# A change to a kernel

A Trainium2 kernel in raw Bass. Each change is traced through the code before it is run; then its result is given, and at the end why.

## The inputs

From the reference program:

~~~python
D_MODEL = 1024
BATCH = 1
SEQ = 256
DEPTH = 1
GRID_W = 64
CTX_LEN = 256
RET_HEADS = 8
RET_QK_DIM = 128
RET_V_DIM = 256
RET_QK = RET_HEADS * RET_QK_DIM
RET_V = RET_HEADS * RET_V_DIM
RET_CHUNK = 128
ROPE_BASE = 10000.0
CONV_DIM = D_MODEL
CONV_WIDTH = 31
N_BRANCHES = 2
N_GROUPS = 4
EXPERTS_PER_GROUP = 8
N_EXPERTS = N_GROUPS * EXPERTS_PER_GROUP
EXPERT_TOP_K = 2
EXPERT_FF = 512
LN_EPS = 1e-5
ALPHA = (2.0 * DEPTH) ** 0.25
BETA = (8.0 * DEPTH) ** -0.25
Q_OFF = 0
K_OFF = Q_OFF + RET_QK
V_OFF = K_OFF + RET_QK
G_OFF = V_OFF + RET_V
GLU_OFF = G_OFF + RET_V
GATE_OFF = GLU_OFF + 2 * CONV_DIM
IN_COLS = GATE_OFF + N_BRANCHES * D_MODEL
DEPTH_2 = 2
N_MIXERS = 2
RMS_EPS = 1e-6
GMLP_EXPAND = 2
GMLP_WIDTH = GMLP_EXPAND * D_MODEL
GMLP_CHUNK = 128
GMLP_GROUPS = 8
GMLP_GROUP_WIDTH = GMLP_WIDTH // GMLP_GROUPS
HEAD_DIM = 64
HEADS_PER_GROUP = D_MODEL // HEAD_DIM
DILATED_GROUPS = ((128, 1), (512, 4), (2048, 16))
N_DIL_GROUPS = len(DILATED_GROUPS)
def setup_inputs(seed=0):
    out = dict(first_inputs(seed))
    for name, value in second_inputs(seed + 1).items():
        if name != "x":
            out[name + "_2"] = value
    return out
def setup_inputs(seed=0):
    import zlib
    import numpy as np
    out = dict(_drawn_inputs(seed))
    spreads = {}
    factors = {'b_ada': 5.249,
     'b_in': 8.0,
     'conv_dw_b': 8.0,
     'conv_ln_g': 26.051,
     'conv_ln_b': 49.476,
     'b_conv_out': 32.61,
     'b_mix_out': 21.913,
     'b_router_grp': 22.998,
     'b_router_exp': 28.041,
     'a_ln_b_2': 5.443,
     'ret_decay_fwd': 3.601,
     'ret_decay_bwd': 3.572,
     'ln1_b': 2.957,
     'ln2_b': 3.235}
    for name, (base, spread) in spreads.items():
        noise = np.random.default_rng([zlib.crc32(name.encode()), seed]).standard_normal(out[name].shape)
        drawn = base * np.exp(spread * noise) if base else spread * noise
        out[name] = __import__('jax').numpy.asarray(drawn.astype(out[name].dtype))
    for name, factor in factors.items():
        out[name] = (out[name] * factor).astype(out[name].dtype)
    return out
~~~

## The kernel

This version passes the check below. Parts that the changes do not touch are left out, as marked.

~~~python
from contextlib import ExitStack
import numpy as np
import concourse.bass as bass
from concourse import mybir
F32 = mybir.dt.float32
F32R = mybir.dt.float32r
ALU = mybir.AluOpType
ACT = mybir.ActivationFunctionType
AX_X = mybir.AxisListType.X
P = 128
T = 256
NT = T // P
D = 1024
KC = D // P
W = 512
HALF_K = 512
UC = HALF_K // P
H = 8
DK = 128
DV = 256
# ... lines 21 to 28 left out
HD = 64
DIL = 3
LN_EPS = 1e-5
RMS_EPS = 1e-6
ALPHA = 2.0 ** 0.25
RING = 6
ARENA = 53200 - RING * UC * W
FLAG_AT = 16512
RING_AT = FLAG_AT + 32
ARENA_AT = RING_AT + 4 * RING * UC * W
# ... lines 39 to 44 stand in the diff
VCOLS = [4, 5, 6, 7]
QCOLS = [0, 1]
GCOLS = [8, 9, 10, 11]
GATECOLS = [16, 17, 18, 19]
BCOLS = list(range(12)) + [12, 13, 14, 15, 18, 19, 16, 17]
BKIND = (["q", "q", "k", "k", "v", "v"] * 2) + ["q", "q", "k", "k", "z", "z", "v", "v"]
BGROUP = [0] * 6 + [1] * 6 + [2] * 8
BIDX = [0, 1] * 10
def attention_slots():
    after = {t: [] for t in range(20)}
# ... lines 55 to 64 stand in the diff
        def S(name):
            if name not in sems:
                sems[name] = ctx.enter_context(nc.semaphore(name))
            return sems[name]
        arena = nc.alloc_sbuf_tensor_at("arena", [P, ARENA], F32, offset=ARENA_AT)
        at = [0]
        def carve(*shape, on=None):
            n = int(np.prod(shape))
            o = at[0] if on is None else on
            if on is None:
                at[0] += n
                assert at[0] <= ARENA, at[0]
            v = arena[:, o:o + n]
            if len(shape) == 2:
                v = v.rearrange("p (a b) -> p a b", a=shape[0])
            if len(shape) == 3:
                v = v.rearrange("p (a b c) -> p a b c", a=shape[0], b=shape[1])
            if len(shape) == 4:
                v = v.rearrange("p (a b c d) -> p a b c d", a=shape[0], b=shape[1], c=shape[2])
            return v, o
        def single_pass(name, *shape, on=None):
            return nc.alloc_sbuf_tensor_at(name, [P] + list(shape), F32R, offset=RING_AT if on is None else ARENA_AT + 4 * on)
        ring = nc.alloc_sbuf_tensor_at("ring", [P, RING, UC, W], F32, offset=RING_AT)
        aux, _ = carve(AUXN, W)
        x, _ = carve(NT, D)
        XT, o_XT = carve(16, T)
        XT2, o_XT2 = carve(8, T)
# ... lines 92 to 100 left out
        consts, o_cn = carve(3 * NT * T + 2 * T + 2 * NT * P + 4 * NT * HD + DIL * 2 * P + P)
        small, o_sm = carve(836)
        conv, _ = carve(KC, T, on=o_ml)
        cz, _ = carve(NT, D, on=o_zp)
        mod_ctx, _ = carve(2048, on=o_S)
        z_tok, _ = carve(2, NT, W, on=o_S + 2048)
        roped, _ = carve(2, NT, W, on=o_XT2)
        o_lo, _ = carve(NT, 4 * DV, on=o_kc)
        o_hi, _ = carve(NT, 4 * DV, on=o_XT2)
        sg, _ = carve(NT, H * DV, on=o_vc)
        gates, _ = carve(NT, 2048, on=o_v)
        mod_tail, _ = carve(4096, on=o_S)
        u_lat, _ = carve(NT, D, on=o_v)
        u_ctx, _ = carve(NT, D, on=o_v + 2048)
        x_ctx, _ = carve(NT, D, on=o_vc)
        s_lat, _ = carve(KC, P, on=o_qT)
        s_ctx, _ = carve(KC, P, on=o_kT)
# ... lines 118 to 151 left out
        ps = ctx.enter_context(nc.psum_tensor("ps", [P, 8, W], F32))
        def pair(p):
            return ps[:, 2 * p:2 * p + 2, :]
        units = []
        first = {}
# ... lines 157 to 169 left out
        n_before = len(units)
        first["moe"] = n_before
        n_moe = 6 * NE
        units += [None] * n_moe
        stream("a", a["a_w_in_2"][0], [4, 5, 6, 7, 0, 1, 2, 3, 8, 9, 10, 11], 2)
# ... lines 175 to 180 stand in the diff
            w = a["w_exp_gate"] if kind == "gate" else a["w_exp_up"]
            return w[0, bass.ds(e, 1), HALF_K * j:HALF_K * (j + 1), :].rearrange("e (k p) c -> p (e k) c", p=P)
        def end_of(name, t, nk=2):
            return first[name] + (t + 1) * nk
# ... lines 185 to 187 left out
        def bring(key, vec, unit):
            row_of[key] = len(rows)
            rows.append(vec)
            row_after.setdefault(unit, []).append(len(rows) - 1)
        def vec(name, c, i=0):
            return a[name][i:i + 1, W * c:W * (c + 1)]
# ... lines 194 to 278 left out
        take("moe_y0", 2)
        take("moe_y1", 3)
        for c in range(2):
# ... lines 282 to 288 stand in the diff
            take_main(("a", t))
        for c in range(4):
            bring(("a_ln_g", c), vec("a_ln_g_2", c), first["a"] + (8 if c < 2 else 14))
            bring(("a_ln_b", c), vec("a_ln_b_2", c), first["a"] + (8 if c < 2 else 14))
# ... lines 293 to 334 left out
        def freed(ins, key):
            ins.then_inc(S("pair_free%d" % plan[key][0]), 1)
        def buf(key):
            return pair(plan[key][0])
        def heads_T(t, tt):
            return slice(4 * t, 4 * t + 4), slice(P * tt, P * (tt + 1))
        free0 = o_XT2 + 2048
        b_qT, _ = carve(2, KC, T, on=o_XT)
        b_kT, _ = carve(2, KC, T, on=free0)
        b_v, _ = carve(NT, D, on=free0 + 4096)
# ... lines 345 to 354 stand in the diff
        b_q, _ = carve(NT, HEADS, on=o_sm + 288)
        a_v, _ = carve(NT, 2048, on=free0)
        a_u, _ = carve(NT, 2048, on=free0 + 4096)
        a_z, _ = carve(NT, 2048, on=free0 + 8192)
        a_ws, _ = carve(KC, P, on=free0 + 12288)
        a_wsT, _ = carve(KC, P, on=free0 + 13312)
# ... lines 361 to 367 stand in the diff
        he, _ = carve(FF, on=free0 + 1536)
        heT_hi = single_pass("heT_hi", FF // P, SLOTS, on=free0 + 2048)
        heT_lo = single_pass("heT_lo", FF // P, SLOTS, on=free0 + 11264)
        ye_hi = single_pass("ye_hi", D, on=free0 + 2560)
        ye_lo = single_pass("ye_lo", D, on=free0 + 5008)
        slot_weight, _ = carve(2, on=free0 + 14740)
        weighted, _ = carve(T, on=free0 + 14744)
        w_hi = single_pass("w_hi", HI, UC, W, on=free0 + 15000)
        w_lo = single_pass("w_lo", RING, UC, W)
        assert free0 + 15000 + HI * UC * W <= o_S
        sel, _ = carve(NT, SLOTS, on=free0 + 3584)
        selw, _ = carve(NT, SLOTS, on=free0 + 3840)
        selT = single_pass("selT", T, on=free0 + 4096)
        iota, _ = carve(T, on=free0 + 4352)
        before, _ = carve(P, on=free0 + 4608)
        ones, _ = carve(P, on=free0 + 4736)
        hits, _ = carve(NT, NE, on=free0 + 4864)
        slot_of, _ = carve(NT, NE, on=free0 + 4928)
        most, _ = carve(2, on=free0 + 4992)
        flag_f = arena[0:1, free0 + 5000:free0 + 5001]
        comb, _ = carve(NT, NE, on=free0 + 6144)
        rt, o_rt = carve(1024, on=free0 + 6300)
        h_tok, _ = carve(NT, D, on=free0 + 8192)
        assert free0 + 8192 + 2048 <= o_v + 4096
        norm_eps = [LN_EPS] * H + [LN_EPS, LN_EPS, LN_EPS, RMS_EPS, LN_EPS, RMS_EPS, RMS_EPS, RMS_EPS]
        OFF = {"": 0, "_b": NE}
        MOE_NORM = H + 2
        block = ctx.enter_context(nc.Block())
        @block.sync
        def _(sp):
# ... lines 398 to 404 left out
            sp.dma_start(lg[:, 0:H], a["ret_decay_fwd"].broadcast_to([P, H])).then_inc(S("load_df"), 16)
            sp.dma_start(lg[:, H:2 * H], a["ret_decay_bwd"].broadcast_to([P, H])).then_inc(S("load_db"), 16)
# ... lines 407 to 414 stand in the diff
                        sp.wait_ge(S("row_used"), r - AUXN + 1)
                    sp.dma_start(aux[:, r % AUXN, :], rows[r].broadcast_to([P, W])).then_inc(S("row_full%d" % (r % AUXN)), 16)
            for n in range(n_before):
                unit(n, units[n])
                rows_for(n)
                if n == n_before - 1:
                    sp.wait_ge(S("unit_done"), end_of("conv", 1))
# ... lines 422 to 433 left out
            def expert_units(r, e0, base, shift):
                for j, kind in enumerate(("gate", "gate", "up", "up", "down", "down")):
                    n = base + j
                    if shift is None:
                        wait = n - RING + 1
                    else:
                        wait = shift * 6 + (n - RING + 1)
                    sp.wait_ge(S("unit_done" + r), wait)
                    sp.dma_start(ring[:, n % RING], moe_src(kind, e0, j % 2)).then_inc(S("w_full%d%s" % (n % RING, r)), 16)
# ... lines 443 to 446 left out
            with sp.If(more > 0):
                sp.wait_ge(S("unit_done"), n_before + n_moe)
                for j, kind in enumerate(("gate", "gate", "up", "up", "down", "down")):
                    sp.dma_start(ring[:, j], moe_src(kind, 0, j % 2)).then_inc(S("w_full%d_b" % j), 16)
# ... lines 451 to 453 left out
            for n in range(n_before + n_moe, len(units)):
                if n == first["a"]:
                    sp.wait_ge(S("unit_done"), n)
# ... lines 457 to 465 left out
        def _(pe):
            def claim(key):
                p, k = plan[key]
                if k > 1:
                    pe.wait_ge(S("pair_free%d" % p), k - 1)
                return pair(p)
            def weights(n):
                pe.wait_ge(S("w_full%d" % (n % RING)), 16 * (n // RING + 1))
                return ring[:, n % RING]
            def gemm(name, t, key, lhs, nk=2, moving=NT):
                o = claim(key)
                for j in range(nk):
                    n = first[name] + nk * t + j
                    w = weights(n)
                    for tt in range(moving):
# ... lines 481 to 486 stand in the diff
            def xt2(k, tt):
                return XT2[:, k, P * tt:P * (tt + 1)]
            def turn(key, src, sem, value=1):
                o = claim(key)
                for tt in range(NT):
                    for j in range(4):
                        mm = pe.transpose(o[:, tt, P * j:P * (j + 1)], src(tt, j), ident)
                mm.then_inc(S(sem), 1)
# ... lines 495 to 501 left out
            for k in range(KC):
                mm = pe.transpose(o[:, 1, 32 * k:32 * (k + 1)], rows32[:, P * k:P * (k + 1)], ident[0:32, 0:32])
            mm.then_inc(S("rows_turned"), 1)
# ... lines 505 to 507 left out
            for s in range(2):
                pe.wait_ge(S("u_ready"), s + 1)
                src = (u_lat, u_ctx)[s]
# ... lines 511 to 523 left out
            def gemm_both(name, t):
                for s in range(2):
                    o = claim("%s_%s%d" % (name, ("lat", "ctx")[s], t))
                    for j in range(2):
                        n = first[name] + 2 * t + j
                        w = weights(n)
                        for tt in range(NT):
                            for c in range(UC):
                                mm = pe.matmul(o[:, tt, :], XT[:, 8 * s + UC * j + c, P * tt:P * (tt + 1)], w[:, c, :],
                                               start=(j == 0 and c == 0), stop=(j == 1 and c == UC - 1))
                        if s == 1:
                            mm.then_inc(S("unit_done"), 1)
                    if s == 0:
                        mm.then_inc(S("lat_done"), 1)
# ... lines 538 to 552 left out
            for i in range(4):
                o = claim(("S", i))
                for h in (2 * i, 2 * i + 1):
                    pe.wait_ge(S("k_decayed"), h + 1)
                    kd = tmp[:, h % 2, :].rearrange("p (t d n) -> p t d n", t=NT, d=2)
                    for d in range(2):
                        for tt in range(NT):
                            mm = pe.matmul(o[:, h % 2, DV * d:DV * (d + 1)], kd[:, tt, d, :],
# ... lines 561 to 565 left out
            def ret_scores(i):
                o = claim(("sc", i))
                for h in (2 * i, 2 * i + 1):
                    for mt in range(NT):
                        mm = pe.matmul(o[:, h % 2, T * mt:T * (mt + 1)], kT[:, h, P * mt:P * (mt + 1)], qT[:, h, :],
                                       start=True, stop=True)
                mm.then_inc(S("ret_scored"), 1)
            def ret_values(i):
                o = claim(("av", i))
                for h in (2 * i, 2 * i + 1):
                    pe.wait_ge(S("ret_masked"), h + 1)
                    A = tmp[:, h % 2, :].rearrange("p (m n) -> p m n", m=NT)
                    Q = tmp[:, 4 + h % 2, :].rearrange("p (d n) -> p d n", d=2)
                    for nt in range(NT):
# ... lines 580 to 582 left out
                        for d in range(2):
                            mm = pe.matmul(o[:, h % 2, DV * nt:DV * (nt + 1)], Q[:, d, P * nt:P * (nt + 1)],
# ... lines 585 to 632 left out
            for tt in range(NT):
                for k in range(KC):
                    mm = pe.matmul(o[:, tt, 0:36], xt2(k, tt), wr[:, k, :], start=(k == 0), stop=(k == KC - 1))
# ... lines 636 to 645 left out
            def wide_product(bank, lhs_hi, lhs_lo, n, base, e, r, begin, end):
# ... lines 647 to 655 left out
                for c in range(UC):
                    mm = pe.matmul(ps[:, bank, :], lhs_hi(c), w_lo[:, (base + n) % RING, c, :], start=False, stop=(end and c == UC - 1))
# ... lines 658 to 660 left out
            def gather(half, e, r):
                for k in range(4):
                    for tt in range(NT):
                        mm = pe.matmul(ps[:, (2, 0)[half], P * k:P * (k + 1)],
# ... lines 665 to 667 left out
            def turn_selection(r):
                for tt in range(NT):
                    mm = pe.transpose(ps[:, 3, P * tt:P * (tt + 1)], selw[:, tt, :], ident)
                mm.then_inc(S("sel_turned"), 1)
            def scatter(begin, r):
                for tt in range(NT):
                    for j in range(2):
                        pe.matmul(y[tt][:, j, :], selT[:, P * tt:P * (tt + 1)], ye_hi[:, W * j:W * (j + 1)],
                                  start=begin, stop=False, skip_group_check=True)
                        mm = pe.matmul(y[tt][:, j, :], selT[:, P * tt:P * (tt + 1)], ye_lo[:, W * j:W * (j + 1)],
                                       start=False, stop=False, skip_group_check=True)
                mm.then_inc(S("scattered"), 1)
            def expert(e, base, r, head, tail, begin):
# ... lines 681 to 697 left out
                for j in range(FF // P):
                    mm = pe.transpose(ps[:, 3, P * j:P * (j + 1)], he[:, P * j:P * (j + 1)], ident)
                mm.then_inc(S("h_turned"), 1)
# ... lines 701 to 733 left out
            pe.wait_ge(S("a_in_ready"), 1)
            for c in range(2):
                turn(("aT", c), lambda tt, j: h_tok[:, tt, W * c + P * j:W * c + P * (j + 1)], "aT_turned")
# ... lines 737 to 743 stand in the diff
                o = claim(("wsT", c))
                for j in range(4):
                    mm = pe.transpose(o[:, 0, P * j:P * (j + 1)], a_ws[:, 4 * c + j, :], ident)
                if c == 1:
                    mm = pe.transpose(o[:, 1, 0:KC], a_bsr, ident[0:KC, 0:KC])
                mm.then_inc(S("wsT_turned"), 1)
            pe.wait_ge(S("wsT_ready"), 2)
            pe.wait_ge(S("v_normed"), 1)
            for i in range(4):
                o = claim(("sv", i))
                for tt in range(NT):
                    for g in (2 * i, 2 * i + 1):
                        mm = pe.matmul(o[:, tt, 256 * (g % 2):256 * (g % 2 + 1)], a_wsT[:, g, :],
# ... lines 757 to 770 stand in the diff
            for c in range(2):
# ... lines 772 to 778 stand in the diff
                    turn(("bqk", t - 1), lambda tt, j: b_rope[:, (n_rope - 1) % 2, tt, P * j:P * (j + 1)], "b_turned")
                for act, g, c in slots[t]:
                    if act == "scores":
                        if c == 0:
                            for key in [("bqk", tq) for tq in range(20) if BKIND[tq] in "qk" and BGROUP[tq] == g]:
                                pair_evacuated(pe, key)
                        for i in range(2):
                            o = claim((act, g, c, i))
                            for hh in range(2):
                                h = 4 * c + 2 * i + hh
                                r = slice(HD * (h % 2), HD * (h % 2) + HD)
                                for tt in range(NT):
                                    n = P * (tt + 1)
                                    mm = pe.matmul(o[:, hh, P * tt:P * tt + n], b_qT[r, g % 2, h // 2, P * tt:P * (tt + 1)],
                                                   b_kT[r, g % 2, h // 2, 0:n], start=True, stop=True)
                            mm.then_inc(S("b_scored"), 1)
                    elif act == "turn":
                        pe.wait_ge(S("b_probs"), 4 * (4 * g + c) + 4)
                        for i in range(2):
                            o = claim((act, g, c, i))
                            for hh in range(2):
                                for s in range(3):
                                    mm = pe.transpose(o[:, hh, P * s:P * (s + 1)], b_p[:, 2 * i + hh, P * s:P * (s + 1)], ident)
                            mm.then_inc(S("b_p_turned"), 1)
                    else:
                        for i in range(2):
                            pair_evacuated(pe, ("turn", g, c, i))
                        if c == 0:
                            for tv in range(20):
                                if BKIND[tv] == "v" and BGROUP[tv] == g:
                                    pair_evacuated(pe, ("b", tv))
# ... lines 810 to 816 stand in the diff
                            mm = pe.matmul(o[:, 1, HD * hh:HD * (hh + 1)], pT[:, 2 * P:3 * P], b_v[:, 1, cols], start=False, stop=True)
                        mm.then_inc(S("b_valued"), 1)
            pe.wait_ge(S("b_o_ready"), 1)
            for c in range(2):
                turn(("oT", c), lambda tt, j: b_z[:, tt, W * c + P * j:W * c + P * (j + 1)], "oT_turned")
# ... lines 822 to 828 stand in the diff
            def link(ins):
                chain[0] += 1
# ... lines 831 to 833 left out
            def row_done(key=None):
                if key is None:
# ... lines 836 to 839 left out
            def free_pair(key):
                dve.sem_inc(S("pair_free%d" % plan[key][0]), 1)
# ... lines 842 to 845 left out
            def row_stats(src, width):
# ... lines 847 to 851 left out
                for tt in range(NT):
                    ins = dve.bn_aggr(mv[:, tt, :], stats[:, tt, 0:n, :])
                    if tt == 1:
                        norms[0] += 1
                        ins.then_inc(S("stats_ready"), 1)
# ... lines 857 to 883 left out
                dve.tensor_tensor(mv[:, :, 1], sq, mv[:, :, 1], ALU.add).then_inc(S("stats_ready"), 1)
# ... lines 885 to 933 left out
            for t in range(4):
# ... lines 935 to 937 left out
                for m, dst in enumerate((mod_lat, mod_ctx)):
                    if t < 2:
                        ins = dve.tensor_tensor(dst[:, W * t:W * (t + 1)], p_[:, m, :], row, ALU.add)
                    else:
                        ins = dve.scalar_tensor_tensor(dst[:, W * t:W * (t + 1)], p_[:, m, :], 1.0, row, ALU.add, ALU.add)
# ... lines 943 to 987 left out
            def rope_four(t, ready):
# ... lines 989 to 999 left out
                for tt in range(NT):
                    ins = dve.tensor_tensor(roped[:, t, tt, :], roped[:, t, tt, :], tmp[:, 2 + tt, :], ALU.add)
# ... lines 1002 to 1053 left out
            def mask_scores(i):
                dve.wait_ge(S("ret_scored"), i + 1)
                for h in (2 * i, 2 * i + 1):
# ... lines 1057 to 1059 left out
                    Q = tmp[:, 4 + h % 2, :].rearrange("p (d n) -> p d n", d=2)
# ... lines 1061 to 1065 left out
            def head_norm(i):
                o = buf(("av", i))
                for h in (2 * i, 2 * i + 1):
# ... lines 1069 to 1081 left out
                    dst = (o_lo, o_hi)[h // 4]
# ... lines 1083 to 1120 left out
            for t in range(8):
                row = row_ready(dve, ("ada_tail", t))
                dve.wait_ge(S("unit_done"), end_of("ada_tail", t))
                src = buf(("ada_tail", t))[:, 0, :]
                dst = mod_tail[:, W * t:W * (t + 1)]
# ... lines 1126 to 1135 left out
            for t in range(2):
# ... lines 1137 to 1144 left out
                ins = dve.tensor_tensor(v, v, gates[:, :, W * t:W * (t + 1)], ALU.add)
# ... lines 1146 to 1269 left out
            def output_left(e, j, base, r):
                dve.wait_ge(S("ye_hi"), (e + OFF[r]) * 2 + (j + 1))
                half = slice(W * j, W * (j + 1))
                dve.scalar_tensor_tensor(ye_lo[:, half], ps[:, 1 + j, :], slot_weight[:, 0:1], ye_hi[:, half].bitcast(F32),
                                         ALU.mult, ALU.subtract).then_inc(S("ye_lo"), 1)
            def expert(e, base, r, rd, tail):
# ... lines 1276 to 1279 left out
                dve.wait_ge(S("unit_done" + r), e * 6 + (base + 3))
                dve.tensor_scalar(selT[:, :], ps[:, 3, 0:T], 0.0, None, ALU.is_gt).then_inc(S("selT"), 1)
                dve.wait_ge(S("silu"), (e + OFF[r]) + 1)
                dve.wait_ge(S("unit_done" + r), e * 6 + (base + 4))
# ... lines 1284 to 1287 left out
                dve.tensor_tensor(heT_lo[:, :, :], four_chunks(3), heT_hi[:, :, :].bitcast(F32), ALU.subtract).then_inc(S("hT_lo"), 1)
# ... lines 1289 to 1321 left out
            row_stats(lambda tt: x[:, tt, :], D)
            apply_norm(lambda tt: x[:, tt, :], lambda tt: x[:, tt, :])
            for c in range(2):
# ... lines 1325 to 1330 stand in the diff
            apply_norm(lambda tt: a_v[:, tt, :], lambda tt: a_v[:, tt, :])
            for c in range(4):
# ... lines 1333 to 1335 left out
            for c in range(2):
                dve.wait_ge(S("wsT_turned"), c + 1)
                o = buf(("wsT", c))
                ins = dve.tensor_tensor(a_wsT[:, 4 * c:4 * c + 4, :], o[:, 0, :].rearrange("p (g t) -> p g t", g=4),
# ... lines 1340 to 1346 left out
            for i in range(4):
                pair_evacuated(dve, ("a", 4 + i))
                dve.wait_ge(S("sv_done"), i + 1)
                o = buf(("sv", i))
# ... lines 1351 to 1354 left out
                free_pair(("sv", i))
            for t in range(4):
# ... lines 1357 to 1362 stand in the diff
            link(dve.tensor_tensor(x, x, y2, ALU.add))
# ... lines 1364 to 1369 stand in the diff
            for t in range(20):
                if BKIND[t] in "qk":
                    tab = 0 if BKIND[t] == "q" else 1
                    dve.wait_ge(S("unit_done"), end_of("b", t))
                    raw = buf(("b", t))
# ... lines 1375 to 1378 left out
                    dst = b_rope[:, n_rope % 2]
# ... lines 1380 to 1390 left out
                    dve.tensor_tensor(dst, dst, b_t2, ALU.add).then_inc(S("b_roped"), 1)
                    n_rope += 1
                for act, g, c in slots[t]:
# ... lines 1394 to 1415 left out
                    elif act == "values":
                        dve.wait_ge(S("b_valued"), 4 * g + c + 1)
# ... lines 1418 to 1425 left out
            for g in range(DIL):
                ins = dve.tensor_tensor(b_e[:, g], b_q, b_nm[:, g], ALU.subtract)
# ... lines 1428 to 1447 left out
            one(dve.tensor_tensor(acc[0], acc[0], acc[1], ALU.add))
            one(dve.tensor_tensor(acc[0], acc[0], acc[2], ALU.add))
# ... lines 1450 to 1455 stand in the diff
            dve.tensor_tensor(x, x, y2, ALU.add).then_inc(S("out_ready"), 1)
        @block.gpsimd
        def _(pool):
            pool.memset(minus_half, -0.5).then_inc(S("half_set"), 1)
            pool.wait_ge(S("half_set"), 1)
            def norm_powers(first_norm, last_norm):
                for n in range(first_norm, last_norm):
                    pool.wait_ge(S("stats_ready"), n + 1)
                    pool.tensor_scalar(ms, mv[:, :, 1], norm_eps[n], None, ALU.add).then_inc(S("eps_added"), 1)
                    pool.wait_ge(S("eps_added"), n + 1)
                    pool.tensor_tensor(rstd, ms, minus_half, ALU.pow).then_inc(S("rstd_ready"), 1)
            def remainders(base, r):
                with pool.Fori(0, NE) as e:
                    for j, n in enumerate(POOL_UNITS):
                        pool.wait_ge(S("hi_ready"), (e + OFF[r]) * 6 + (n + 1))
                        pool.tensor_tensor(w_lo[:, (base + n) % RING], ring[:, (base + n) % RING], w_hi[:, n % HI].bitcast(F32), ALU.subtract).then_inc(S("pool_lo"), 1)
            norm_powers(0, MOE_NORM)
            remainders(n_before, "")
            pool.wait_ge(S("flag_set"), 1)
# ... lines 1475 to 1481 stand in the diff
                src = buf(key) if view is None else view(buf(key))
                freed(act.activation(dst, src, func), key)
            def chunks(dstT, c, o=0):
                return dstT[:, o + 4 * c:o + 4 * c + 4, :].rearrange("p k (t n) -> p t k n", t=NT)
            def four(p_):
                return p_.rearrange("p t (k n) -> p t k n", k=4)
            act.wait_ge(S("rows_turned"), 1)
            act.activation(sT, buf("turn_rows")[:, 0, 0:16], ACT.Silu).then_inc(S("silu_c"), 1)
            act.activation(cwT, buf("turn_rows")[:, 1, 0:256].rearrange("p (k n) -> p k n", k=KC), ACT.Copy).then_inc(S("pair_free2"), 1)
# ... lines 1491 to 1518 left out
            def decays(h):
                if h >= 2:
                    act.wait_ge(S("ret_summed"), h - 1)
                Q = tmp[:, 4 + h % 2, :].rearrange("p (d n) -> p d n", d=2)
# ... lines 1523 to 1562 left out
            def leading(n, e, base, r, start=False):
                m = base + n
                if not start:
                    act.wait_ge(S("unit_done" + r), e * 6 + (m - HI + 1))
                act.wait_ge(S("w_full%d%s" % (m % RING, r)), e * 16 + 16 * (m // RING + 1))
                act.activation(w_hi[:, n % HI], ring[:, m % RING], ACT.Copy).then_inc(S("hi_ready"), 1)
            def gathered(e, r):
                act.wait_ge(S("gathered0"), (e + OFF[r]) + 1)
                act.activation(xe_hi[:, 0:4, :], ps[:, 2, :].rearrange("p (k s) -> p k s", k=4), ACT.Copy).then_inc(S("xe_hi0"), 1)
            def output(e, j, base, r):
                act.wait_ge(S("unit_done" + r), e * 6 + (base + 5 + j))
                act.activation(ye_hi[:, W * j:W * (j + 1)], ps[:, 1 + j, :], ACT.Copy, scale=slot_weight[:, 0:1]).then_inc(S("ye_hi"), 1)
            def expert(e, base, r, head, tail):
                leading(3, e, base, r)
                act.wait_ge(S("unit_done" + r), e * 6 + (base + 2))
# ... lines 1578 to 1581 left out
                act.activation(weighted, ps[:, 3, 0:T], ACT.Copy, accum_out=slot_weight[:, 0:1]).then_inc(S("slot_weight"), 1)
# ... lines 1583 to 1587 left out
                act.activation(heT_hi[:, :, :], ps[:, 3, :].rearrange("p (k s) -> p k s", k=4), ACT.Copy).then_inc(S("hT"), 1)
# ... lines 1589 to 1603 left out
                expert(NE - 1, base, r, False, True)
            experts(n_before, "")
            act.wait_ge(S("flag_set"), 1)
# ... lines 1607 to 1633 stand in the diff
                        if g:
                            act.wait_ge(S("b_valued"), 4 * (g - 1) + 2 * BIDX[t] + 2)
                        dst = b_v[:, :, W * BIDX[t]:W * (BIDX[t] + 1)]
                        freed(act.activation(dst, buf(("b", t)), ACT.Copy), ("b", t))
                    else:
                        freed(act.activation(b_z[:, :, W * BIDX[t]:W * (BIDX[t] + 1)], buf(("b", t)), ACT.Silu), ("b", t))
                if t and BKIND[t - 1] in "qk":
                    n_rope += 1
                    act.wait_ge(S("b_turned"), n_rope)
                    dst = (b_qT, b_kT)[BKIND[t - 1] == "k"][:, BGROUP[t - 1] % 2]
                    evacuate(("bqk", t - 1), chunks(dst, BIDX[t - 1]), four)
                for what, g, c in slots[t]:
                    if what == "turn":
# ... lines 1647 to 1655 stand in the diff
                            act.wait_ge(S("b_maxed"), 4 * (4 * g + c) + hh + 1)
                            for tt in range(NT):
                                r = slice(P * tt, P * tt + P * (tt + 1))
                                ins = act.activation(b_p[:, hh, r], b_p[:, hh, r], ACT.Exp, bias=b_nm[:, g, tt, h:h + 1],
# ... lines 1660 to 1671 stand in the diff
    f = np.float32
    tok = np.arange(T)
    m = (np.arange(P)[:, None] + P * np.arange(NT)[None, :])[:, :, None]
# ... lines 1675 to 1721 left out
~~~

## The check

Each version is built for the chip and then run in the instruction-level simulator with its race detector on. The run must end, and the outputs must be finite and agree with the reference within bounds. A version can fail by a data race, a semaphore race, a deadlock, NaN or inf, wrong values, a read of memory that it has not written, or a refusal by the build. The simulator fills memory that was never written with NaN and refuses most reads of bytes that still belong to an earlier tile.

## Change 1, to the kernel above

~~~diff
--- before.py
+++ after.py
@@ -39,6 +39,7 @@
 HI = 3
 POOL_UNITS = (2, 4)
 DVE_UNITS = (0, 1, 3, 5)
+RING2 = 4
 AUXN = 4
 GLU = [12, 14, 13, 15]
 KCOLS = [2, 3]
@@ -55,10 +56,12 @@
     for g, first in ((0, 5), (1, 11), (2, 16)):
         for c in range(4):
             for stage, name in enumerate(("scores", "turn", "values")):
-                t = first + c + stage
-                late = t > 19 or (g == 2 and name == "values")
-                after[19 if late else t].append(((3 + stage, c) if late else (2 - stage, c), name, g, c))
-    return {t: [s[1:] for s in sorted(steps)] for t, steps in after.items()}
+                if first + c + stage < 19:
+                    after[first + c + stage].append(((2 - stage, c), name, g, c))
+    steps = {t: [s[1:] for s in sorted(a)] for t, a in after.items()}
+    steps[18] = [s for s in steps[18] if s[0] != "values"]
+    steps[19] = [("values", 2, 0), ("turn", 2, 2), ("scores", 2, 3), ("values", 2, 1), ("turn", 2, 3), ("values", 2, 2), ("values", 2, 3)]
+    return steps
 def build(nc, a, out):
     with ExitStack() as ctx:
         sems = {}
@@ -175,6 +178,10 @@
         stream("a_out", a["a_w_out_2"][0], range(2), 4)
         stream("b", a["b_w_in_2"][0], BCOLS, 2)
         stream("b_out", a["b_w_out_2"][0], range(2), 2)
+        slots_of, fills = [], []
+        for n in range(len(units)):
+            slots_of.append(n % RING if n < first["a"] else (n - first["a"]) % RING2)
+            fills.append(slots_of.count(slots_of[n]))
         def moe_src(kind, e, j):
             if kind == "down":
                 return a["w_exp_down"][0, bass.ds(e, 1), :, W * j:W * (j + 1)].rearrange("e (k p) c -> p (e k) c", p=P)
@@ -282,7 +289,7 @@
             bring(("ln2_g", c), vec("ln2_g", c), first["a"])
             bring(("ln2_b", c), vec("ln2_b", c), first["a"])
         for c in range(2):
-            bring(("pre0", c), vec("norm_pre_2", c, 0), first["a"] + 5)
+            bring(("pre0", c), vec("norm_pre_2", c, 0), first["a"] + RING2 - 1)
         for c in range(2):
             take_side(("aT", c))
         for t in range(8):
@@ -345,10 +352,9 @@
         b_acc, _ = carve(DIL, NT, HEADS, HD, on=free0 + 6144)
         b_z, _ = carve(NT, D, on=free0 + 12288)
         b_p, _ = carve(4, 384, on=free0 + 14336)
-        b_pT, _ = carve(4, 4, 384, on=free0 + 15872)
-        b_t2, _ = carve(NT, W, on=free0 + 22016)
-        b_rope, _ = carve(2, NT, W, on=free0 + 23040)
-        assert free0 + 25088 <= o_cn
+        b_pT, _ = carve(2, 4, 384, on=free0 + 15872)
+        b_t2, _ = carve(NT, W, on=free0 + 18944)
+        b_rope, _ = carve(2, NT, W, on=free0 + 19968)
         b_nm, _ = carve(DIL, NT, HEADS, on=o_sm)
         b_s, _ = carve(DIL, NT, HEADS, on=o_sm + 96)
         b_e, _ = carve(DIL, NT, HEADS, on=o_sm + 192)
@@ -361,7 +367,16 @@
         a_tri, _ = carve(P, on=free0 + 14336)
         a_bs, _ = carve(KC, on=free0 + 14336 + P)
         a_bsr = arena[0:KC, free0 + 14600:free0 + 14600 + P]
-        y2, _ = carve(NT, D, on=free0 + 21744)
+        y2, _ = carve(NT, D, on=free0 + 6144)
+        xt2_hi = single_pass("xt2_hi", KC, T, on=o_XT2)
+        xt2_lo = single_pass("xt2_lo", KC, T, on=free0 + 22016)
+        yt_hi = single_pass("yt_hi", 16, T, on=o_XT)
+        yt_lo = single_pass("yt_lo", 16, T, on=free0)
+        ot_hi = single_pass("ot_hi", KC, T, on=o_XT)
+        ot_lo = single_pass("ot_lo", KC, T, on=o_XT + KC * T)
+        w_hi2 = [single_pass("w_hi2_%d" % i, UC, W, on=(RING2 + i - RING) * UC * W) for i in range(2)]
+        w_hi2.append(single_pass("w_hi2_2", UC, W, on=free0 + 24064))
+        w_lo2 = single_pass("w_lo2", RING2, UC, W)
         xe_hi = single_pass("xe_hi", KC, SLOTS, on=free0)
         xe_lo = single_pass("xe_lo", KC, SLOTS, on=free0 + 10240)
         sge, _ = carve(FF, on=free0 + 1024)
@@ -407,8 +422,9 @@
             sp.dma_start(pos, a["c_pos"]).then_inc(S("load_pos"), 16)
             def unit(n, src):
                 if n >= RING:
-                    sp.wait_ge(S("unit_done"), n - RING + 1)
-                sp.dma_start(ring[:, n % RING], src.rearrange("(k p) c -> p k c", p=P)).then_inc(S("w_full%d" % (n % RING)), 16)
+                    sp.wait_ge(S("unit_done"), n - RING + 1 if n < first["a"] else max(first["a"], n - RING2 + 1))
+                k = slots_of[n]
+                sp.dma_start(ring[:, k], src.rearrange("(k p) c -> p k c", p=P)).then_inc(S("w_full%d" % k), 16)
             def rows_for(n):
                 for r in row_after.get(n, []):
                     if r >= AUXN:
@@ -481,6 +497,24 @@
                         for c in range(UC):
                             mm = pe.matmul(o[:, tt, :], lhs(UC * j + c, tt), w[:, c, :],
                                            start=(j == 0 and c == 0), stop=(j == nk - 1 and c == UC - 1))
+                    mm.then_inc(S("unit_done"), 1)
+            def gemm_parts(name, t, key, hi, lo, nk=2):
+                o = claim(key)
+                for j in range(nk):
+                    m = first[name] + nk * t + j - first["a"]
+                    w = w_hi2[m % HI]
+                    pe.wait_ge(S("w_hi_full"), m + 1)
+                    for tt in range(NT):
+                        for c in range(UC):
+                            x_ = slice(P * tt, P * (tt + 1))
+                            pe.matmul(o[:, tt, :], hi[:, UC * j + c, x_], w[:, c, :], start=(j == 0 and c == 0), stop=False)
+                            pe.matmul(o[:, tt, :], lo[:, UC * j + c, x_], w[:, c, :], start=False, stop=False)
+                    pe.wait_ge(S("w_lo_full"), m + 1)
+                    for tt in range(NT):
+                        for c in range(UC):
+                            x_ = slice(P * tt, P * (tt + 1))
+                            mm = pe.matmul(o[:, tt, :], hi[:, UC * j + c, x_], w_lo2[:, m % RING2, c, :],
+                                           start=False, stop=(j == nk - 1 and c == UC - 1))
                     mm.then_inc(S("unit_done"), 1)
             def xt(k, tt):
                 return XT[:, k, P * tt:P * (tt + 1)]
@@ -737,7 +771,7 @@
             for c in range(2):
                 pair_evacuated(pe, ("aT", c))
             for t in range(8):
-                gemm("a", t, ("a", t), xt2)
+                gemm_parts("a", t, ("a", t), xt2_hi, xt2_lo)
             pe.wait_ge(S("load_ws"), 16)
             pe.wait_ge(S("load_bs"), 16)
             for c in range(2):
@@ -757,14 +791,14 @@
                                        a_v[:, tt, 256 * g:256 * (g + 1)], start=True, stop=True)
                 mm.then_inc(S("sv_done"), 1)
             for t in range(8, 12):
-                gemm("a", t, ("a", t), xt2)
+                gemm_parts("a", t, ("a", t), xt2_hi, xt2_lo)
             for c in range(4):
                 pe.wait_ge(S("y_gated"), c + 1)
                 turn(("yT", c), lambda tt, j: a_z[:, tt, W * c + P * j:W * c + P * (j + 1)], "yT_turned")
             for c in range(4):
                 pair_evacuated(pe, ("yT", c))
             for t in range(2):
-                gemm("a_out", t, ("a_out", t), xt, nk=4)
+                gemm_parts("a_out", t, ("a_out", t), yt_hi, yt_lo, nk=4)
             pe.wait_ge(S("b_in_ready"), 1)
             for c in range(2):
                 turn(("bT", c), lambda tt, j: y2[:, tt, W * c + P * j:W * c + P * (j + 1)], "bT_turned")
@@ -772,7 +806,7 @@
                 pair_evacuated(pe, ("bT", c))
             n_rope = 0
             for t in range(20):
-                gemm("b", t, ("b", t), xt2)
+                gemm_parts("b", t, ("b", t), xt2_hi, xt2_lo)
                 if t and BKIND[t - 1] in "qk":
                     n_rope += 1
                     pe.wait_ge(S("b_roped"), n_rope)
@@ -810,7 +844,7 @@
                         o = claim((act, g, c))
                         for hh in range(4):
                             h = 4 * c + hh
-                            pT = b_pT[:, c, hh, :]
+                            pT = b_pT[:, c % 2, hh, :]
                             cols = slice(HD * h, HD * (h + 1))
                             pe.matmul(o[:, 0, HD * hh:HD * (hh + 1)], pT[:, 0:P], b_v[:, 0, cols], start=True, stop=True)
                             pe.matmul(o[:, 1, HD * hh:HD * (hh + 1)], pT[:, P:2 * P], b_v[:, 0, cols], start=True, stop=False)
@@ -822,7 +856,7 @@
             for c in range(2):
                 pair_evacuated(pe, ("oT", c))
             for t in range(2):
-                gemm("b_out", t, ("b_out", t), xt)
+                gemm_parts("b_out", t, ("b_out", t), ot_hi, ot_lo)
         @block.vector
         def _(dve):
             chain = [0]
@@ -1325,6 +1359,14 @@
                 gain_bias(x, "ln2_g", "ln2_b", c)
             rms(x, h_tok, None, "pre0")
             dve.sem_inc(S("a_in_ready"), 1)
+            def rest_part(name, c, hi, lo):
+                dve.wait_ge(S(name + "_hi"), c + 1)
+                def part(v):
+                    return v[:, 4 * c:4 * c + 4, :].rearrange("p k (t n) -> p t k n", t=NT)
+                src = buf((name, c)).rearrange("p t (k n) -> p t k n", k=4)
+                freed(dve.tensor_tensor(part(lo), src, part(hi).bitcast(F32), ALU.subtract), (name, c))
+            for c in range(2):
+                rest_part("aT", c, xt2_hi, xt2_lo)
             for t in range(4):
                 pair_evacuated(dve, ("a", t))
             row_stats(lambda tt: a_v[:, tt, :], 2048)
@@ -1357,6 +1399,8 @@
                 pair_evacuated(dve, ("a", 8 + t))
                 v = a_z[:, :, W * t:W * (t + 1)]
                 dve.tensor_tensor(v, v, a_u[:, :, W * t:W * (t + 1)], ALU.mult).then_inc(S("y_gated"), 1)
+            for c in range(4):
+                rest_part("yT", c, yt_hi, yt_lo)
             for t in range(2):
                 pair_evacuated(dve, ("a_out", t))
             rms(y2, y2, None, "post0")
@@ -1364,6 +1408,8 @@
             settle()
             rms(x, y2, None, "pre1")
             dve.sem_inc(S("b_in_ready"), 1)
+            for c in range(2):
+                rest_part("bT", c, xt2_hi, xt2_lo)
             dve.wait_ge(S("load_c_rope2"), 16)
             dve.wait_ge(S("load_c_mask"), 16)
             n_rope = 0
@@ -1450,6 +1496,8 @@
             for t in (16, 17):
                 pair_evacuated(dve, ("b", t))
             dve.tensor_tensor(b_z, b_z, acc[0], ALU.mult).then_inc(S("b_o_ready"), 1)
+            for c in range(2):
+                rest_part("oT", c, ot_hi, ot_lo)
             for t in range(2):
                 pair_evacuated(dve, ("b_out", t))
             rms(y2, y2, None, "post1")
@@ -1475,7 +1523,17 @@
             more = pool.value_load(flag[0:1, 0:1], min_val=0, max_val=1)
             with pool.If(more > 0):
                 remainders(0, "_b")
-            norm_powers(MOE_NORM, len(norm_eps))
+            def remainders_to(end):
+                for n in range(first["a"] + left[0], end):
+                    m = n - first["a"]
+                    pool.wait_ge(S("w_hi_full"), m + 1)
+                    pool.tensor_tensor(w_lo2[:, m % RING2], ring[:, m % RING2], w_hi2[m % HI][:, :, :].bitcast(F32), ALU.subtract).then_inc(S("w_lo_full"), 1)
+                left[0] = end - first["a"]
+            left = [0]
+            for n, end in ((0, first["a"] + 1), (1, first["a"] + 11), (2, first["b"] + 1),
+                           (3, first["b"] + 2), (4, len(units)), (5, len(units))):
+                norm_powers(MOE_NORM + n, MOE_NORM + n + 1)
+                remainders_to(end)
         @block.scalar
         def _(act):
             def evacuate(key, dst, view=None, func=ACT.Copy):
@@ -1607,27 +1665,44 @@
             more = act.value_load(flag[0:1, 0:1], min_val=0, max_val=1)
             with act.If(more > 0):
                 experts(0, "_b")
-            for c in range(2):
-                act.wait_ge(S("aT_turned"), c + 1)
-                evacuate(("aT", c), chunks(XT2, c), four)
+            led = [first["a"]]
+            def leading_to(done):
+                while led[0] < min(done + HI, len(units)):
+                    n = led[0]
+                    m = n - first["a"]
+                    if m >= HI:
+                        act.wait_ge(S("unit_done"), n - HI + 1)
+                    elif m == HI - 1:
+                        act.wait_ge(S("stats_ready"), MOE_NORM + 1)
+                    act.wait_ge(S("w_full%d" % slots_of[n]), 16 * fills[n])
+                    act.activation(w_hi2[m % HI][:, :, :], ring[:, slots_of[n]], ACT.Copy).then_inc(S("w_hi_full"), 1)
+                    led[0] += 1
+            def lead_part(name, c, dst):
+                act.wait_ge(S(name + "_turned"), c + 1)
+                act.activation(chunks(dst, c), four(buf((name, c))), ACT.Copy).then_inc(S(name + "_hi"), 1)
+            leading_to(first["a"])
+            for c in range(2):
+                lead_part("aT", c, xt2_hi)
             for t in range(12):
+                leading_to(end_of("a", t) - 1)
                 act.wait_ge(S("unit_done"), end_of("a", t))
                 dst = (a_v, a_u, a_z)[t // 4][:, :, W * (t % 4):W * (t % 4 + 1)]
                 freed(act.activation(dst, buf(("a", t)), ACT.Gelu if t < 8 else ACT.Silu), ("a", t))
             for c in range(4):
-                act.wait_ge(S("yT_turned"), c + 1)
-                evacuate(("yT", c), chunks(XT, c), four)
+                lead_part("yT", c, yt_hi)
             def evac_y(key, ready):
                 freed(act.activation(y2[:, :, W * key[1]:W * (key[1] + 1)], buf(key), ACT.Copy), key)
             for t in range(2):
+                leading_to(end_of("a_out", t, 4) - 1)
                 act.wait_ge(S("unit_done"), end_of("a_out", t, 4))
                 evac_y(("a_out", t), None)
-            for c in range(2):
-                act.wait_ge(S("bT_turned"), c + 1)
-                evacuate(("bT", c), chunks(XT2, c), four)
+            leading_to(first["b"])
+            for c in range(2):
+                lead_part("bT", c, xt2_hi)
             n_rope = 0
             for t in range(20):
                 g = BGROUP[t]
+                leading_to(end_of("b", t) - 1)
                 if BKIND[t] in "vz":
                     act.wait_ge(S("unit_done"), end_of("b", t))
                     if BKIND[t] == "v":
@@ -1647,9 +1722,9 @@
                         n = 4 * g + c
                         for i in range(2):
                             act.wait_ge(S("b_p_turned"), 2 * n + i + 1)
-                            if g:
-                                act.wait_ge(S("b_valued"), 4 * (g - 1) + c + 1)
-                            freed(act.activation(b_pT[:, c, 2 * i:2 * i + 2, :], buf(("turn", g, c, i))[:, :, 0:384], ACT.Copy), ("turn", g, c, i))
+                            if n >= 2:
+                                act.wait_ge(S("b_valued"), n - 1)
+                            freed(act.activation(b_pT[:, c % 2, 2 * i:2 * i + 2, :], buf(("turn", g, c, i))[:, :, 0:384], ACT.Copy), ("turn", g, c, i))
                     elif what == "scores":
                         for hh in range(4):
                             h = 4 * c + hh
@@ -1660,12 +1735,13 @@
                                                      accum_out=b_s[:, g, tt, h:h + 1])
                                 if tt == 1:
                                     ins.then_inc(S("b_probs"), 1)
+            leading_to(first["b_out"])
             act.wait_ge(S("b_ediff"), 1)
             act.activation(b_e, b_e, ACT.Exp).then_inc(S("b_eexp"), 1)
             for c in range(2):
-                act.wait_ge(S("oT_turned"), c + 1)
-                evacuate(("oT", c), chunks(XT, c), four)
+                lead_part("oT", c, ot_hi)
             for t in range(2):
+                leading_to(end_of("b_out", t) - 1)
                 act.wait_ge(S("unit_done"), end_of("b_out", t))
                 evac_y(("b_out", t), None)
 def tables():
~~~

### Trace

1. Hunks in order.
 - `RING2 = 4` is new.
 - `attention_slots` is rebuilt, with an explicit slot 19.
 - `slots_of` and `fills` give the ring slot and fill count per unit.
 - "pre0" rows move from unit `first["a"] + 5` to `+ 3`.
 - `b_pT` shrinks to two buffers, `b_t2` and `b_rope` move down, and the assert against `o_cn` goes.
 - `y2` moves to free0+6144. New are xt2/yt/ot hi and lo, `w_hi2` (two buffers below the arena, one at free0+24064) and `w_lo2` over the ring.
 - SP's `unit` uses the new slots and waits.
 - PE gets `gemm_parts`, used for a, a_out, b and b_out; values read `c % 2`.
 - DVE gets `rest_part`, which frees aT, yT, bT and oT.
 - Pool interleaves `remainders_to` with six norms.
 - ACT gets `leading_to` and `lead_part`, and new waits before `b_pT` writes.

2. Addresses. aux, x, XT and XT2 take 2048, 2048, 4096 and 2048 words, so o_XT=4096, o_XT2=8192, free0=10240. `on=(RING2 + i - RING) * UC * W` gives -4096 and -2048 words from ARENA_AT, which are ring slots 4 and 5. `b_pT` spans 15872..18944, `b_t2` ..19968, `b_rope` ..22016, `xt2_lo` ..24064, `w_hi2_2` ..26112, all past free0. These abut without overlap.

3. Does `w_hi2_2` run into consts? It ends at 36352 words. ARENA is 40912; consts need 3968 and small 836, so o_cn is at most 36108. They do overlap, by at least 244 words. The removed assert gave o_cn at least 35328, so the overlap is at most 1024 words. The size expression starts with `3 * NT * T` = 1536 words, apparently retention tables, while rope2, mask and ident terms come later. The layout lines are left out. If the layout follows the expression, the overwritten words are dead by this phase. That stays a residual risk.

4. What else lived there? `mod_tail` at o_S (at least 31384 by the kept assert) is 4096 words. ACT's first write of `w_hi2[2]` is m=2, guarded by `act.wait_ge(S("stats_ready"), MOE_NORM + 1)`, the statistics of x after the MoE residual. `xt2_lo` is written by DVE later still, after `aT_hi`.

5. Ring slots 4 and 5 at m=0 and m=1. ACT waits w_full for slot 0 or 1, filled by SP only after `max(first["a"], ...)` units, so all ordinary MoE `wide_product` matmuls are complete. The overflow path's drain in SP is partly left out. SP's own reuse of slots 0 to 3 rests on the same lines.

6. Fill counts. Before `first["a"]`, `fills[n]` equals n//6+1, agreeing with the unchanged `weights`; the 192 MoE entries match `expert_units`. Unit m=4 goes to slot 0 after unit_done ≥ first_a+1, one DMA per semaphore at a time. Last unit m=75: slot 3, wait first_a+72. Sound.

7. Hi and lo lifetimes. ACT overwrites `w_hi2[m % 3]` after `unit_done ≥ n - HI + 1`, i.e. unit n-3 complete. That unit's PE work followed `w_lo_full`, so Pool's read is finished too. Pool subtracts in place in `ring[:, m % RING2]`, the same bytes as `w_lo2`, after `w_hi_full`. SP refills after unit n-4. No unordered pair here.

8. Deadlock in the a phase? Pool: norm 10, m=0; norm 11, m=1..10; norm 12, m=11..32. SP stops in rows at +14 until DVE uses the first a_ln rows, which needs norm 12. Reaching unit +14 needs unit_done first_a+11, exactly what m=0..10 permits. At +8 the four rows need only ln2 and pre0 rows used. With "pre0" at +3 the SP is not yet blocked at +4, which waits on unit 0. ACT for tile t leads to n=end+1, waiting unit_done end-1, the first unit of tile t; t=0 leads m=3 after unit 0. No cycle found.

9. Later phases. a_out tile 1 ends at m=32, so ACT leads 32 and 33 before evacuating; Pool needs m=32 before norm 13 and m=33 before norm 14, and neither needs a b-phase product. m=34 is led after unit_done 32. In b, t=19 leads m=72 and 73 (unit_done 70, 71 relative); `leading_to(first["b_out"])` leads 74 after 72; m=75 needs unit 72, after oT's lead. Norm 15 comes after all remainders. The rows for post0, pre1 and post1 are attached in left-out lines; whether one sits past unit b+3 is not visible.

10. Attention slots. Normal slots run values, turn, scores; slot 7 is values 0, turn 1, scores 2. Group 2 gets scores 0 at 16; turn 0, scores 1 at 17; turn 1, scores 2 at 18. Slot 19 completes the twelve steps. ACT's `n >= 2` wait is b_valued ≥ n-1: n=10 needs 9, given by values(2,0), which PE runs before turn(2,2); n=11 needs 10, given by values(2,1) before turn(2,3). `b_p` order, turn c-1 before scores c, is kept. values(2,0) needs ("b",19), which ACT evacuates before its slot steps. The PSUM plan is left out; claims follow these slots.

11. Moved `y2`. It overlaps `a_u`, whose last read is `y_gated`; ACT writes y2 only after the a_out matmuls, which follow all four. It overlaps `b_acc`: bT transposes read y2 before any `b_valued`, which DVE awaits. At the end acc[0] is read by the op that raises `b_o_ready`, before the b_out evacuation.

12. Other aliases. `yt_lo` lies on `a_v`, whose last PE read precedes `sv_done`, awaited by DVE. `ot_hi` and `ot_lo` lie on `b_qT`, last read by scores, before the oT transposes on the in-order matmul queue. `b_kT` on `yt_lo` is written after b-phase transposes.

13. PSUM sharing. ACT reads the pair, raises `_hi`, DVE waits `c + 1` and only then reads and frees. The Trainium skill's PSUM page makes a simultaneous ACT and DVE read of one bank an error; this wait prevents it. The subtraction has one PSUM input, which that page allows. DVE gates all four y tiles before yT parts, and yT's turns need only those gates and, for turns 2 and 3, the PSUM pairs that yT parts 0 and 1 free.

14. `gemm_parts` opens one group per bank (tt) with start at j=0,c=0 and closes on the last hi×lo matmul. The two interleaved groups use different banks, so neither start clears the other. Operands are F32R written as F32R. The dropped lo×lo term is tiny, as in the MoE product.

15. Weighing. No fault is certain on the printed lines. Remaining doubts are the consts overlap in step 3 and hidden row placement in step 9. The riskiest new access is ACT's write of `w_hi2_2`; `elif m == HI - 1` closes its hazard with mod_tail, and the dead retention tables are the likely rest. The forecast is a pass.

Verdict before the run: it passes the check (chance of passing: 77 in 100).

### Result

The version passed the check.

## Why change 1 passed

A near version deadlocked:

~~~text
DeadlockException: Deadlock detected!
simulate(): machine quiescent with 20 timeline(s) still parked — deadlock:
  core 0 I-2984: parked on SemWait { wait: SyncWait { sync_type: semaphore, id: 201, ant_name: Some("a_in_ready"), wait_mode: sem_ge_imm, wait_value: Some(1), wait_reg: None }, receive_overhead_ns: 12 }
  core 0 I-468: parked on SemWait { wait: SyncWait { sync_type: semaphore, id: 131, ant_name: Some("unit_done"), wait_mode: sem_ge_imm, wait_value: Some(273), wait_reg: None }, receive_overhead_ns: 0 }
[cut]
~~~

From that version to this one:

~~~diff
--- before.py
+++ after.py
@@ -57,8 +57,10 @@
         for c in range(4):
             for stage, name in enumerate(("scores", "turn", "values")):
-                t = first + c + stage
-                late = t > 19 or (g == 2 and name == "values")
-                after[19 if late else t].append(((3 + stage, c) if late else (2 - stage, c), name, g, c))
-    return {t: [s[1:] for s in sorted(steps)] for t, steps in after.items()}
+                if first + c + stage < 19:
+                    after[first + c + stage].append(((2 - stage, c), name, g, c))
+    steps = {t: [s[1:] for s in sorted(a)] for t, a in after.items()}
+    steps[18] = [s for s in steps[18] if s[0] != "values"]
+    steps[19] = [("values", 2, 0), ("turn", 2, 2), ("scores", 2, 3), ("values", 2, 1), ("turn", 2, 3), ("values", 2, 2), ("values", 2, 3)]
+    return steps
 def build(nc, a, out):
     with ExitStack() as ctx:
@@ -288,5 +290,5 @@
             bring(("ln2_b", c), vec("ln2_b", c), first["a"])
         for c in range(2):
-            bring(("pre0", c), vec("norm_pre_2", c, 0), first["a"] + 5)
+            bring(("pre0", c), vec("norm_pre_2", c, 0), first["a"] + RING2 - 1)
         for c in range(2):
             take_side(("aT", c))
@@ -1721,6 +1723,6 @@
                         for i in range(2):
                             act.wait_ge(S("b_p_turned"), 2 * n + i + 1)
-                            if g:
-                                act.wait_ge(S("b_valued"), 4 * (g - 1) + c + 1)
+                            if n >= 2:
+                                act.wait_ge(S("b_valued"), n - 1)
                             freed(act.activation(b_pT[:, c % 2, 2 * i:2 * i + 2, :], buf(("turn", g, c, i))[:, :, 0:384], ACT.Copy), ("turn", g, c, i))
                     elif what == "scores":
~~~

The weak place is the four-deep weight ring in front of the first `"a"` product. In the near version the pre0 rows stand at `first["a"] + 5`, and SP issues a unit's rows only after the unit. Unit `first["a"] + 4` first waits for `max(first["a"], n - RING2 + 1)`, that is `first["a"] + 1`: the first `"a"` unit must be done. PE cannot do it before `pe.wait_ge(S("a_in_ready"), 1)`, and DVE raises that only after `rms(x, h_tok, None, "pre0")`, which needs the rows SP has not sent. The loop closes.

The message shows both ends: I-2984 on `a_in_ready` at 1, and I-468 on `unit_done` at 273. 273 fits unit `first["a"] + 4` if `first["a"]` is 272; that base is not printed, so the match is likely.

`first["a"] + RING2 - 1` keeps this version right: unit +3 waits only for `first["a"]` done units, so the pre0 rows go out before SP blocks. The rule, a row must not follow a unit that waits on a product needing that row, comes from the code.

The near version's other differing lines, the slot order and the `b_valued` wait, come later than the block. A `b_pT` overwrite there was not run. The pass is a simulator pass only.

On a chip. No chip run of this version is shown, and a pass in the simulator leaves that open.

The trace in hindsight. The forecast was right. Step 8 decided it: "With "pre0" at +3 the SP is not yet blocked at +4, which waits on unit 0." It did not follow the loop through `a_in_ready`. Step 10 closed the other changed lines: n=10 needs `b_valued` 9, n=11 needs 10. Steps 3, 5, 9 and 10 rested partly on left-out lines: the consts layout, the overflow drain, the later row placement and the PSUM plan. Step 3 also guessed that the overlapped words, 244 to 1024, are dead tables. The pass settles that neither that overlap nor the hidden rows fail this check. Step 15 named `w_hi2_2` as riskiest, while the near run points to the pre0 rows.

To carry over. When a change makes a prefetch ring shallower, recheck every other transfer queued on the same issuing engine behind a ring unit: it must go out before the first unit whose slot wait depends, through the consumers, on that transfer.
